# A change to a kernel

A Trainium2 kernel in Tile. Each change is traced through the code before it is run; then its result is given, and at the end why.

## The inputs

From the reference program:

~~~python
D_MODEL = 1024
BATCH = 1
SEQ = 256
DEPTH = 2
GRID_W = 64
CTX_LEN = 256
EPS = 1e-6
ROPE_BASE = 10000.0
MLA_HEADS = 8
MLA_NOPE = 64
MLA_ROPE = 32
MLA_V = 64
MLA_Q_RANK = 256
MLA_KV_RANK = 128
Q_BLOCK = 128
RET_HEADS = 4
RET_DK = 64
RET_DV = 128
RET_CHUNK = 128
GLA_HEADS = 4
GLA_DK = 64
GLA_DV = 128
GLA_GATE_RANK = 16
GLA_TAU = 16.0
GLA_CHUNK = 64
N_BRANCH = 3
BRANCH_W = 512
D_FF = 2816
N_EXPERTS = 8
TOP_K = 2
N_DENSE = (DEPTH + 1) // 2
N_MOE = DEPTH // 2
IN_SPLITS = (
    MLA_Q_RANK, MLA_KV_RANK, MLA_ROPE,
    RET_HEADS * RET_DK, RET_HEADS * RET_DK, RET_HEADS * RET_DV, RET_HEADS * RET_DV,
    GLA_HEADS * GLA_DK, GLA_HEADS * GLA_DK, GLA_HEADS * GLA_DV, GLA_HEADS * GLA_DV,
    2 * GLA_GATE_RANK,
    N_BRANCH * D_MODEL,
)
IN_TOTAL = sum(IN_SPLITS)
kernel_name = 'hybrid_mla_retnet_gla_moe_prefix_dit'
~~~

The reference program's inputs, by name, type and shape:

~~~text
x: float32 [1, 256, 1024]
c: float32 [1, 1024]
ctx: float32 [1, 256, 1024]
c_ctx: float32 [1024]
mod_w: float32 [2, 1024, 6144]
mod_b: float32 [2, 6144]
norm1_w: float32 [2, 1024]
norm2_w: float32 [2, 1024]
w_in: float32 [2, 1024, 6592]
mla_q_norm: float32 [2, 256]
mla_w_uq: float32 [2, 256, 768]
mla_kv_norm: float32 [2, 128]
mla_w_ukv: float32 [2, 128, 1024]
ret_decay_logit: float32 [2, 2, 4]
ret_norm_w: float32 [2, 512]
gla_w_gate: float32 [2, 2, 16, 256]
gla_b_gate: float32 [2, 2, 256]
gla_norm_w: float32 [2, 512]
w_branch: float32 [2, 3, 512, 1024]
w_out: float32 [2, 1024, 1024]
ffn_w_gate: float32 [1, 1024, 2816]
ffn_w_up: float32 [1, 1024, 2816]
ffn_w_down: float32 [1, 2816, 1024]
moe_router: float32 [1, 1024, 8]
moe_w_gate: float32 [1, 8, 1024, 2816]
moe_w_up: float32 [1, 8, 1024, 2816]
moe_w_down: float32 [1, 8, 2816, 1024]
final_norm_w: float32 [1024]
~~~

## The kernel

This version passes the check below. Parts that the changes do not touch are left out, as marked.

~~~python
from contextlib import ExitStack
import numpy as np
import concourse.bass as bass
import concourse.tile as tile
from concourse import mybir
F32 = mybir.dt.float32
F32R = mybir.dt.float32r
I32 = mybir.dt.int32
AF = mybir.ActivationFunctionType
OP = mybir.AluOpType
AX = mybir.AxisListType.X
D = 1024
KT = D // 128
CTX = 256
NT = 4
EPS = 1e-6
GRID_W = 64
IN_TOTAL = 6592
C_CQ, C_RQ, C_RK, C_RV, C_RG, C_GQ, C_GK, C_GV, C_GR, C_GZ, C_BG = (
    0, 416, 672, 928, 1440, 1952, 2208, 2464, 2976, 3488, 3520)
FF = 2816
NFT = FF // 128
NE = 8
MLA_SCALE = 96.0 ** -0.5
S1 = ((3, 2, 2), 5, 9)
S2 = ((15, 3, 2), 7, 3)
BIG = 4
AHEAD = 2
def _constants():
# ... lines 30 to 32 left out
    def put(name, a):
        a = np.asarray(a, f).reshape(128, -1)
        off[name] = (sum(c.shape[1] for c in cols), a.shape[1])
        cols.append(a)
    put("ident", np.eye(128))
    def angles(pos, half):
        inv = (f(10000.0) ** (-np.arange(half, dtype=f) / f(half))).astype(f)
        ang = pos.astype(f)[:, None] * inv[None, :]
        return np.cos(ang).astype(f), np.sin(ang).astype(f)
    mc, ms, rc, rs = [], [], [], []
    for t in range(2):
        pos = t * 128 + p
        cr, sr = angles(pos // GRID_W, 8)
        cc, sc = angles(pos % GRID_W, 8)
        mc.append(np.concatenate([cr, cr, cc, cc], 1))
        ms.append(np.concatenate([-sr, sr, -sc, sc], 1))
        c, s = angles(pos, 32)
        rc.append(np.concatenate([c, c], 1))
        rs.append(np.concatenate([-s, s], 1))
    put("sel2", (p[:, None] % 32) == np.arange(2)[None, :])
    put("mcos", np.concatenate(mc, 1))
    put("msin", np.concatenate(ms, 1))
    put("rcos", np.concatenate(rc, 1))
    put("rsin", np.concatenate(rs, 1))
    q = np.arange(256)
    put("dist", np.stack([q[None, :] - (k * 128 + p)[:, None] for k in range(2)], 1))
    s_, i_ = p[:, None], p[None, :]
    blk = i_ // 64
    same = (s_ // 64) == blk
    def rng(lo, hi):
        return ((s_ > lo) & (s_ <= hi)).astype(f)
    c = blk * 64 + 31
    fwd = [rng(-1, i_), rng(i_, 127), rng(c, i_) - rng(i_, c),
           np.where(i_ >= 64, rng(63, i_), rng(i_, 63))]
    def rng2(lo, hi):
        return ((s_ >= lo) & (s_ < hi)).astype(f)
    c = blk * 64 + 32
    bwd = [rng2(i_, 128), rng2(0, i_), rng2(i_, c) - rng2(c, i_),
           np.where(i_ < 64, rng2(i_, 64), rng2(64, i_))]
    put("gm0", np.concatenate(fwd, 1) / 16.0)
    put("gm1", np.concatenate(bwd, 1) / 16.0)
    put("mfb", np.concatenate([np.where(same, (i_ >= s_), 1.0), same & (i_ <= s_)], 1))
    put("upper", s_ < i_)
    put("iota", np.broadcast_to(np.arange(128), (128, 128)))
    put("iota4", np.broadcast_to(128 + np.arange(128) % 32, (128, 128)))
    e = np.arange(8)
    put("place", np.broadcast_to(e, (128, 8)))
    put("tie", np.broadcast_to(7 - np.arange(7), (128, 7)))
    cap = np.full(8, 128)
    cap[BIG] = 160
    put("cap", np.broadcast_to(cap, (128, 8)))
    put("elt", np.broadcast_to((e[None, :] < e[:, None]).reshape(1, 64), (128, 64)))
    return np.ascontiguousarray(np.concatenate(cols, 1)), off
CST, COFF = _constants()
class Kern:
    def __init__(s, tc, A, out, dbg=None):
        s.tc, s.nc, s.A, s.out, s.dbg = tc, tc.nc, A, out, dbg or {}
        s.n = 0
        s.sz = {}
        s.usage = False
        s.nw, s.every = 0, 0
        s.mload = s.mmm = None
    def t(s, pool, shape, dt=F32, tag=None, bufs=None):
        s.n += 1
        b4 = int(np.prod(shape[1:])) * 4
        o = s.sz.get(tag, (0, 0))
        s.sz[tag] = (max(b4, o[0]), max(bufs or 1, o[1]))
        kw = {} if bufs is None else {"bufs": bufs}
        return pool.tile(list(shape), dt, name=f"{tag}_{s.n}", tag=tag, **kw)
    def ps(s, tag):
        return s.t(s.pp, [128, 512], F32, tag, s.psb[tag])
    def dump(s, name, ap):
        if name in s.dbg:
            s.nc.sync.dma_start(s.dbg[name], ap)
    def cst(s, name, shape=None):
        return s.cm[name]
    def consts(s, pool, names):
        o0 = COFF[names[0]][0]
        o1 = sum(COFF[names[-1]])
        c = s.t(pool, [128, o1 - o0], F32, "c_" + names[0], 1)
        s.nc.gpsimd.dma_start(c, s.A["cst"][:, o0:o1])
        for n in names:
            o, w = COFF[n]
            s.cm[n] = c[:, o - o0:o - o0 + w]
    def region(s, name):
        return s.tc.tile_pool(name=f"{name}{s.n}", bufs=1, reuse_waits="tile")
    def load(s, out, in_):
        s.last = s.nc.sync.dma_start(out, in_).ins
    def copy(s, eng, out, in_):
        if eng == "a":
            s.nc.scalar.copy(out, in_)
        else:
            s.nc.vector.tensor_copy(out, in_)
    def split(s, hi, lo, src):
        s.nc.scalar.copy(hi, src)
        s.nc.vector.tensor_tensor(lo, src, hi.bitcast(F32), OP.subtract)
    def weight(s, src, scale=None, raws=None):
        a, b = src.shape[1], src.shape[2]
        hi = s.t(s.ring, [128, a, b], F32R, "wh", s.rb[1])
        lo = s.t(s.ring, [128, a, b], F32R, "wl", s.rb[2])
        st = (a + 1) // 2
        for k in range(0, a, st):
            n = min(st, a - k)
            raw = s.t(s.ring, [128, n, b], F32, "raw", s.rb[0])
            s.load(raw, src[:, k:k + n])
            if raws is not None:
                raws += [raw[:, j] for j in range(n)]
            if scale is None:
                s.split(hi[:, k:k + n], lo[:, k:k + n], raw)
            else:
                for j in range(n):
                    f = scale[:, k + j:k + j + 1]
                    s.nc.scalar.mul(hi[:, k + j], raw[:, j], f)
                    s.nc.vector.scalar_tensor_tensor(lo[:, k + j], raw[:, j], f, hi[:, k + j].bitcast(F32),
                                                     OP.mult, OP.subtract)
        return hi, lo
    def mm3(s, ps, l, r, first, last):
        m = s.nc.tensor.matmul
        m(ps, l[0], r[0], start=first, stop=False)
        m(ps, l[0], r[1], start=False, stop=False)
        m(ps, l[1], r[0], start=False, stop=last)
    def mmw(s, ps, items, first, last, wleft):
        m = s.nc.tensor.matmul
        ops = []
        for l, r in items:
            ops.append((l[0], r[0]))
            ops.append((l[0], r[1]) if wleft else (l[1], r[0]))
        for l, r in items:
            ops.append((l[1], r[0]) if wleft else (l[0], r[1]))
        for i, (l, r) in enumerate(ops):
            m(ps, l, r, start=first and i == 0, stop=last and i == len(ops) - 1)
    def rsqrt(s, out, v, n):
        s.nc.vector.tensor_scalar(v, v, EPS, None, OP.add)
        s.nc.gpsimd.tensor_tensor(out, v, s.mhalf[:, :n], OP.pow)
    def small(s, n, tag="sm"):
        return s.t(s.cp, [128, n], F32, f"{tag}{n}", 6)
    def start(s):
        nc, A = s.nc, s.A
        cp = s.cp
        s.cm = {}
        s.consts(cp, ["ident", "sel2"])
        s.ident = s.cst("ident")
        s.vrow = {}
        s.nrow = 0
        s.vcol = cp.tile([128, 128], F32, name="vcol")
        s.vectors(nc.scalar, ("c", "c_ctx"))
        th = cp.tile([128, 16], F32, name="th")
        nc.scalar.activation(th, s.vcol[:, 0:16], AF.Tanh, scale=0.5)
        nc.vector.scalar_tensor_tensor(th, th, 1.0, s.vcol[:, 0:16], OP.add, OP.mult)
        s.cond = cp.tile([128, KT, 32], F32, name="cond")
        nc.vector.memset(s.cond, 0.0)
        nc.vector.tensor_scalar(s.cond[:, :, 0:2], th.rearrange("p (s k) -> p k s", s=2), 0.5, None, OP.mult)
        s.mhalf = cp.tile([128, 8], F32, name="mhalf")
        nc.gpsimd.memset(s.mhalf, -0.5)
        s.one = cp.tile([128, 1], F32, name="one")
        nc.gpsimd.memset(s.one, 1.0)
        s.vectors(nc.scalar, ("norm1_w", "norm2_w"))
    def vectors(s, q, names):
        nc = s.nc
        rows = s.t(s.sb, [128, 128], F32, "t2", s.nt2)
        r0 = s.nrow
        for name in names:
            a = s.A[name]
            n = int(np.prod(a.shape)) // 128
            if len(a.shape) == 2:
                a = a.rearrange("l (r p) -> (l r) p", p=128)
            else:
                a = a.rearrange("(r p) -> r p", p=128)
            q.dma_start(rows[s.nrow - r0:s.nrow - r0 + n, :], a)
            s.vrow[name] = (s.nrow, n)
            s.nrow += n
        n = s.nrow - r0
        ps = s.ps("tr")
        nc.tensor.transpose(ps[:, :n], rows[:n], s.ident[:n, :n])
        nc.vector.tensor_copy(s.vcol[:, r0:r0 + n], ps[:, :n])
    def head_norms(s):
        s.vectors(s.nc.gpsimd, ("mla_q_norm", "mla_kv_norm", "ret_norm_w", "gla_norm_w"))
        s.hn = s.cp.tile([128, 16], F32, name="hn")
        r0 = s.vrow["ret_norm_w"][0]
        s.nc.vector.tensor_scalar(s.hn, s.vcol[:, r0:r0 + 16], 0.5, None, OP.mult)
    def vc(s, name, l, per):
        r = s.vrow[name][0] + l * per
        return s.vcol[:, r:r + per]
    def mod_start(s):
        nc = s.nc
        rows = s.t(s.sb, [96, 128], F32, "t2", s.nt2)
        nc.scalar.dma_start(rows, s.A["mod_b"].rearrange("l (r p) -> (l r) p", p=128))
        ps = s.ps("tr")
        nc.tensor.transpose(ps[:, :96], rows, s.ident[:96, :96])
        s.bcol = s.cp.tile([128, 2, 48], F32, name="bcol")
        nc.vector.tensor_copy(s.bcol, ps[:, :96].rearrange("p (l r) -> p l r", l=2))
        s.modc = [s.cp.tile([128, 48, 2], F32, name=f"modc{l}") for l in range(2)]
        s.mods = [(l, c) for l in range(2) for c in range(48) if (l, c) >= (0, 16)]
    def mod_load(s, raw, l, c, n):
        s.load(raw, s.A["mod_w"][l].rearrange("(k p) c -> p k c", p=128)[:, :, c * 128:(c + n) * 128])
        return l, c, n, raw
    def mod_mm(s, l, c, n, raw):
        nc = s.nc
        ps = s.ps("mm")
        w = n * 128
        for k in range(KT):
            j = 32 * (k % 4)
            nc.tensor.matmul(ps[j:j + 32, :w], s.cond[:, k, :], raw[:, k, :], start=(k < 4), stop=(k >= 4))
        part = s.t(s.sb, [128, 512], F32, "t2", s.nt2)
        nc.scalar.copy(part[:, :w], ps[:, :w])
        return l, c, n, part
    def mod_fin(s, l, c, n, part):
        nc = s.nc
        pt = s.ps("mm")
        for b in range(n):
            nc.tensor.matmul(pt[:, 2 * b:2 * b + 2], part[:, b * 128:(b + 1) * 128], s.cst("sel2"),
                             start=True, stop=True)
        nc.vector.tensor_tensor(s.modc[l][:, c:c + n, :], pt[:, :2 * n].rearrange("p (b s) -> p b s", b=n),
                                s.bcol[:, l, c:c + n].unsqueeze(2).to_broadcast([128, n, 2]), OP.add)
    def mod_acc(s, l, c, n, raw):
        v = s.nc.vector
        acc = s.t(s.sb, [128, 2, 128], F32, "mpart", 1)
        for st in range(2):
            v.tensor_scalar(acc[:, st], raw[:, 0], s.cond[:, 0, st:st + 1], None, OP.mult)
            for k in range(1, KT):
                v.scalar_tensor_tensor(acc[:, st], raw[:, k], s.cond[:, k, st:st + 1], acc[:, st], OP.mult, OP.add)
        return l, c, n, acc
    def mod_col(s, l, c, n, acc):
        nc = s.nc
        pt = s.ps("mm")
        for st in range(2):
            nc.tensor.matmul(pt[:, st:st + 1], acc[:, st], s.one, start=True, stop=True)
        nc.vector.tensor_scalar(s.modc[l][:, c], pt[:, 0:2], s.bcol[:, l, c:c + 1], None, OP.add)
    def tick(s):
        s.nw += 1
        if s.every and s.nw % s.every == 0:
            s.trickle()
    def trickle(s):
        ld, mm = s.mload, s.mmm
        s.mload = s.mmm = None
        if mm:
            s.mod_col(*mm)
        if ld:
            s.mmm = s.mod_acc(*ld)
        if s.mods:
            l, c = s.mods.pop(0)
            s.mload = s.mod_load(s.t(s.sb, [128, KT, 128], F32, "mraw", 1), l, c, 1)
    def mod_until(s, l, c):
        while any(x < (l, c) for x in [m[:2] for m in (s.mmm, s.mload) if m] + s.mods[:1]):
            s.trickle()
    def mod_scale(s, l, part, w, out=None, k0=0, k1=KT):
        out = s.t(s.cp, [128, KT, 2], F32, "cola", 2) if out is None else out
        n = k1 - k0
        s.nc.vector.scalar_tensor_tensor(out[:, k0:k1], s.modc[l][:, part * 8 + k0:part * 8 + k1], 1.0,
                                         w[:, k0:k1].unsqueeze(2).to_broadcast([128, n, 2]), OP.add, OP.mult)
        return out
    def mod_shift(s, l, part):
        return s.modc[l][:, part * 8:part * 8 + 8]
    def mod_rows(s, l, part, k, f=1.0, pool=None):
        nc = s.nc
        g = s.t(pool or s.rg, [128, 1024], F32, f"grow{k}", 1)
        for j in range(2):
            ps = s.ps("sc")
            for b in range(4):
                i = part * 8 + j * 4 + b
                nc.tensor.matmul(ps[:, b * 128:(b + 1) * 128], s.modc[l][:, i, k:k + 1].to_broadcast([128, 128]),
                                 s.ident, start=True, stop=True)
            nc.scalar.mul(g[:, j * 512:(j + 1) * 512], ps, f)
        return g
    def norm_xn(s, x, out):
        nc = s.nc
        v, r = s.small(1), s.small(1)
        nc.scalar.activation(out, x, AF.Square, scale=1.0 / 32.0, accum_out=v)
        s.rsqrt(r, v, 1)
        nc.vector.tensor_scalar(out, x, r, None, OP.mult)
        return r
    def norm_u(s, xn, tiles, a, b):
        u = s.u_tiles()
        for st in (1, 0):
            if (0 if st else 2) in tiles:
                for k in range(0, KT, 2):
                    s.u_part(u, xn, a, b, st, k)
        return u
    def u_tiles(s):
        return s.t(s.sb, [128, KT, 512], F32R, "uh", 1), s.t(s.sb, [128, KT, 512], F32R, "ul", 1)
    def u_part(s, u, xn, a, b, st, k0):
        nc = s.nc
        t0 = 0 if st else 2
        c = slice(t0 * 128, t0 * 128 + 256)
        ps = s.ps("tr")
        uf = s.t(s.sb, [128, 512], F32, "t2", s.nt2)
        for j in range(2):
            k, o = k0 + j, j * 256
            for t in range(2):
# ... lines 322 to 329 left out
        s.split(u[0][:, k0:k0 + 2, c], u[1][:, k0:k0 + 2, c], uf.rearrange("p (k c) -> p k c", k=2))
    def nat(s, chunks, n, act, tiles, evac, tag="mm"):
        kk = sum(c[3] for c in chunks)
        for t in tiles:
            ps = s.ps(tag)
            i = 0
            sl = slice(t * 128, (t + 1) * 128)
            for hi, lo, k0, nk in chunks:
                s.mmw(ps[:, :n], [((act[0][:, k0 + k, sl], act[1][:, k0 + k, sl]), (hi[:, k, :n], lo[:, k, :n]))
                                  for k in range(nk)], i == 0, i + nk == kk, False)
                i += nk
            evac(t, ps)
            s.tick()
    def tra(s, chunks, m0, M, act, c0, c1, ps=None):
        ps = s.ps("mm") if ps is None else ps
        kk = sum(c[3] for c in chunks)
        i = 0
        for hi, lo, k0, nk in chunks:
            s.mmw(ps[:M, c0:c1], [((hi[:, k, m0:m0 + M], lo[:, k, m0:m0 + M]),
                                   (act[0][:, k0 + k, c0:c1], act[1][:, k0 + k, c0:c1])) for k in range(nk)],
                  i == 0, i + nk == kk, True)
            i += nk
        s.tick()
        return ps
    def wcols(s, w, c0, n, scale=None, raws=None):
        K = w.shape[0] // 128
        v = w.rearrange("(k p) c -> p k c", p=128)
        step = min(K, max(1, 2048 // n))
        out = []
        for k0 in range(0, K, step):
            nk = min(step, K - k0)
            hi, lo = s.weight(v[:, k0:k0 + nk, c0:c0 + n], None if scale is None else scale[:, k0:k0 + nk], raws)
            out.append((hi, lo, k0, nk))
        return out
    def rope(s, x, nh, w, half, cos, sin):
        nc = s.nc
        g = w // (2 * half)
        a = s.t(s.sb, [128, 512], F32, "t2", s.nt2)[:, :nh * w].rearrange("p (h w) -> p h w", h=nh)
        b = s.t(s.sb, [128, 512], F32, "t2", s.nt2)[:, :nh * w].rearrange("p (h w) -> p h w", h=nh)
        cb = cos.unsqueeze(1).to_broadcast([128, nh, w])
        nc.vector.tensor_tensor(a, x, cb, OP.mult)
# ... lines 371 to 377 left out
    def s8(s, dt=F32, shape=(128, 4, 512)):
        return s.t(s.sb, shape, dt, "s8", s.ns8)
    def mla_in(s, l, u, TQ):
        nc, A = s.nc, s.A
# ... lines 382 to 385 left out
        def evac(t, ps):
            qq = t in TQ
            v, r = s.small(2), s.small(2)
            j = s.t(s.sb, [128, 512], F32, "t2", s.nt2)
            if qq:
                nc.scalar.activation(j[:, :256], ps[:, 0:256], AF.Square, scale=1.0 / 16.0, accum_out=v[:, 0:1])
# ... lines 392 to 394 left out
            s.rsqrt(r[:, lo:2], v[:, lo:2], 2 - lo)
            cn = s.t(s.sb, [128, 512], F32, "t2", s.nt2)
            if qq:
                nc.vector.tensor_scalar(cn[:, 0:256], ps[:, 0:256], r[:, 0:1], None, OP.mult)
            nc.vector.tensor_scalar(cn[:, 256:384], ps[:, 256:384], r[:, 1:2], None, OP.mult)
            kr = s.t(s.sb, [128, 1, 32], F32, "kr", NT)
            s.kr[t] = kr
            nc.scalar.copy(kr[:, 0], ps[:, 384:416])
# ... lines 403 to 413 left out
    def mla_up(s, l, TQ):
# ... lines 415 to 421 left out
        for t in range(NT):
            sl = slice(t * 128, (t + 1) * 128)
            if t in TQ:
                qn = s.t(s.rg, [128, 8, 96], F32, "qn", 2)
                for h0, nh in ((0, 5), (5, 3)):
                    ps = s.ps("mm")
                    n = nh * 96
                    i = 0
# ... lines 430 to 447 left out
            cs = (s.cqh[:, 2, sl], s.cql[:, 2, sl])
            ps = s.ps("mm")
            s.mm3(ps, cs, (hv[:, :, 0:64], lv[:, :, 0:64]), True, True)
            s.copy("v", kn[:, :, 0:64], ps.rearrange("p (h d) -> p h d", d=64))
            nc.gpsimd.tensor_copy(kn[:, :, 64:96], s.kr[t].to_broadcast([128, 8, 32]))
            ps = s.ps("mm")
            s.mm3(ps, cs, (hv[:, :, 64:128], lv[:, :, 64:128]), True, True)
            s.copy("a", vv[:, t], ps)
# ... lines 456 to 498 left out
    def silu_gate(s, l, c, o, u, TQ):
        nc = s.nc
        def evac(t, ps):
            th = s.t(s.sb, [128, 512], F32, "th", 4)
            nc.scalar.activation(th, ps, AF.Tanh, scale=0.5)
            nc.vector.scalar_tensor_tensor(th, th, 1.0, ps, OP.add, OP.mult)
            nc.vector.tensor_tensor(o[:, t], o[:, t], th, OP.mult)
        s.nat(s.wcols(s.A["w_in"][l], c, 512), 512, u, TQ, evac)
    def ret_in(s, l, u, TQ):
        nc, A = s.nc, s.A
        qkT = s.s8()
        def evac(t, ps):
            lo = 0 if t in TQ else 256
            x = s.t(s.sb, [128, 512], F32, "t2", s.nt2)
            s.copy("a", x[:, lo:], ps[:, lo:])
            if t >= 2:
                s.rope(x.rearrange("p (h d) -> p h d", d=64), 8, 64, 32,
                       s.cst("rcos")[:, (t - 2) * 64:(t - 1) * 64], s.cst("rsin")[:, (t - 2) * 64:(t - 1) * 64])
            pt = s.ps("tr")
            b0 = lo // 128
            for b in range(b0, 4):
                nc.tensor.transpose(pt[:, b * 128:(b + 1) * 128], x[:, b * 128:(b + 1) * 128], s.ident)
            s.copy("v", qkT[:, b0:, t * 128:(t + 1) * 128], pt[:, lo:].rearrange("p (b q) -> p b q", q=128))
        ch = s.wcols(A["w_in"][l], C_RQ, 512)
        for t in range(NT):
            lo = 0 if t in TQ else 256
            ps = s.ps("mm")
            i = 0
            for hi, lw, k0, nk in ch:
                for k in range(nk):
                    sl = slice(t * 128, (t + 1) * 128)
                    s.mm3(ps[:, lo:], (u[0][:, k0 + k, sl], u[1][:, k0 + k, sl]),
                          (hi[:, k, lo:], lw[:, k, lo:]), i == 0, i == KT - 1)
                    i += 1
            evac(t, ps)
            s.tick()
        return qkT
    def ret_decay(s):
        nc = s.nc
        x = s.cp.tile([128, 16], F32, name="rdl")
        src = s.A["ret_decay_logit"].rearrange("l d h -> (l d h)").unsqueeze(0).to_broadcast([128, 16])
        nc.gpsimd.dma_start(x, src)
        e = s.cp.tile([128, 16], F32, name="rde")
        nc.scalar.activation(e, x, AF.Abs)
        nc.scalar.activation(e, e, AF.Exp, scale=-1.0)
        nc.scalar.activation(e, e, AF.Ln, bias=1.0)
        s.lg = s.cp.tile([128, 16], F32, name="rlg")
        nc.vector.scalar_tensor_tensor(s.lg, x, 0.0, e, OP.min, OP.subtract)
        s.lgn = s.cp.tile([128, 16], F32, name="rlgn")
        nc.vector.tensor_scalar(s.lgn, s.lg, -1.0, None, OP.mult)
        s.lg256 = s.cp.tile([128, 16], F32, name="rl256")
        nc.vector.tensor_scalar(s.lg256, s.lg, 256.0, None, OP.mult)
    def ret_head_D(s, l, h):
# ... lines 552 to 555 left out
        D1 = s.t(s.rg, [128, 512], F32, "D", 3)
        tmp = s.t(s.sb, [128, 512], F32, "t2", s.nt2)
        nc.vector.tensor_scalar(tmp, d, 0.0, s.lg[:, f:f + 1], OP.max, OP.mult)
        nc.vector.tensor_scalar(D0, d, 0.0, s.lgn[:, b:b + 1], OP.min, OP.mult)
        nc.vector.tensor_tensor(D0, D0, tmp, OP.add)
        nc.scalar.activation(D0, D0, AF.Exp)
        nc.vector.scalar_tensor_tensor(D0, d, 0.0, D0, OP.is_equal, OP.add)
        t2 = s.t(s.sb, [128, 512], F32, "t2", s.nt2)
        nc.scalar.activation(D1, d, AF.Exp, bias=s.lg256[:, f:f + 1], scale=s.lg[:, f:f + 1])
        nc.scalar.activation(t2, d, AF.Exp, bias=s.lg256[:, b:b + 1], scale=s.lgn[:, b:b + 1])
        nc.gpsimd.tensor_tensor(D1, D1, t2, OP.add)
        return D0, D1
    def ret_core(s, l, qkT, rv, out, need_ctx):
        nc = s.nc
        T0 = 0 if need_ctx else 2
        for h in range(4):
# ... lines 572 to 577 left out
            for kts, q0, Dm, o in blocks:
                ps = s.ps("sc")
                for j, kt in enumerate(kts):
                    nc.tensor.matmul(ps[:, j * 256:(j + 1) * 256], kk[:, kt * 128:(kt + 1) * 128],
                                     qq[:, q0:q0 + 256], start=True, stop=True)
                nc.vector.scalar_tensor_tensor(Am[:, o:o + 2].rearrange("p a b -> p (a b)"), ps, 0.125, Dm,
                                               OP.mult, OP.mult)
            O = s.ps("sc")
            for t in range(T0, NT):
                srcs = [(0, 0), (1, 1)] if t < 2 else [(2, 0), (3, 1), (4, 2), (5, 3)]
                q0 = (t % 2) * 128
                for i, (a, kt) in enumerate(srcs):
                    nc.tensor.matmul(O[:, t * 128:(t + 1) * 128], Am[:, a, q0:q0 + 128],
                                     rv[:, kt, h * 128:(h + 1) * 128], start=(i == 0), stop=(i == len(srcs) - 1))
            n = NT - T0
            st, mv, r = s.t(s.sb, [128, 4, 6], F32, "bst", 2), s.t(s.sb, [128, 4, 2], F32, "bmv", 2), s.small(4)
            for t in range(T0, NT):
                nc.vector.bn_stats(st[:, t], O[:, t * 128:(t + 1) * 128])
                nc.vector.bn_aggr(mv[:, t], st[:, t])
            var = s.small(4)
            nc.vector.tensor_scalar(var[:, T0:], mv[:, T0:, 1], EPS, None, OP.add)
            nc.gpsimd.tensor_tensor(r[:, T0:], var[:, T0:], s.mhalf[:, :n], OP.pow)
            for t in range(T0, NT):
                sl = slice(t * 128, (t + 1) * 128)
                nc.vector.tensor_scalar(out[:, t, h * 128:(h + 1) * 128], O[:, sl], mv[:, t, 0:1], r[:, t:t + 1],
                                        OP.subtract, OP.mult)
    def yT(s, y, tiles):
        nc = s.nc
        yh = s.s8(F32R)
        yl = s.s8(F32R)
        for t in tiles:
            pt = s.ps("tr")
            for b in range(4):
                nc.tensor.transpose(pt[:, b * 128:(b + 1) * 128], y[:, t, b * 128:(b + 1) * 128], s.ident)
            sl = slice(t * 128, (t + 1) * 128)
            s.split(yh[:, :, sl], yl[:, :, sl], pt.rearrange("p (b q) -> p b q", q=128))
        return yh, yl
    def gla_in(s, l, u, TQ):
# ... lines 616 to 618 left out
        gz, wg = gzw[:, 0], gzw[:, 1]
        nc.gpsimd.memset(gz[32:33], 1.0)
        nc.gpsimd.memset(wg, 0.0)
        for d in range(2):
            nc.gpsimd.dma_start(wg[16 * d:16 * d + 16, 256 * d:256 * d + 256], A["gla_w_gate"][l, d])
        nc.gpsimd.dma_start(wg[32:33, :], A["gla_b_gate"][l].rearrange("d c -> (d c)").unsqueeze(0))
        ps = s.tra(s.wcols(A["w_in"][l], C_GZ, 32), 0, 32, u, 0, 512)
        s.copy("a", gz[0:32], ps[0:32])
        la, e = s.s8(), s.s8()
        for t in range(NT):
            ps = s.ps("mm")
            nc.tensor.matmul(ps, gz[:, t * 128:(t + 1) * 128], wg, start=True, stop=True)
            nc.scalar.activation(e[:, t], ps, AF.Abs)
# ... lines 632 to 647 left out
    def gla_states(s):
        S = []
        for d in range(2):
            S.append([])
            for p in range(2):
                S[d].append([])
                for v in range(2):
                    x = s.t(s.rg, [128, 256], F32, f"S{d}{p}{v}", 1)
                    s.nc.gpsimd.memset(x, 0.0)
                    S[d][p].append(x)
        return S
    def gla_core(s, la, gqk, gv, out, need_ctx):
        nc = s.nc
        S = s.gla_states()
# ... lines 662 to 665 left out
        def prep(t, d, q_on):
            r = []
            buf = s.s8(F32, (128, 2, 5, 128))
            for p in range(2):
# ... lines 670 to 676 left out
                q, k = gqk[:, p, sl], gqk[:, 2 + p, sl]
                dec = s.t(s.sb, [128, 1], F32, "gdec", 8)
                e = 127 if d == 0 else 0
                nc.gpsimd.tensor_copy(dec, ex[:, 0, e:e + 1])
                kk = buf[:, p, 0:2]
                qq = off = None
                if q_on:
# ... lines 684 to 688 left out
                    a, b = (slice(64, 128), slice(0, 64)) if d == 0 else (slice(0, 64), slice(64, 128))
                    nc.gpsimd.tensor_tensor(off[:, a], q[:, a], ex[:, 3, a], OP.mult)
                    nc.gpsimd.tensor_tensor(off[:, b], k[:, b], ex[:, 3, b], OP.mult)
                else:
                    nc.vector.tensor_tensor(kk[:, 0], k, ex[:, 1], OP.mult)
                r.append((qq, kk, off, dec))
            pre[t, d] = r
        def update(t, d):
# ... lines 697 to 718 left out
        def state(d):
            return None if seen[d] == 0 else [S[d][p][seen[d] % 2] for p in range(2)]
        def output(t, sts):
            am = s.t(s.rg, [128, 4, 128], F32, "gA", 1)
            v4 = lambda x: x.rearrange("p (h q) -> p h q", h=4)
            for g in range(2):
                X = s.ps("sc")
                pb = 64 * g
                for p in range(2):
# ... lines 728 to 735 left out
                    nc.tensor.matmul(X[64:128, o:o + 64], of[:, 64:128], of[:, 0:64], start=True, stop=True)
                ab = s.t(s.sb, [128, 512], F32, "t2", s.nt2).rearrange("p (h q) -> p h q", h=2)
                nc.vector.tensor_tensor(ab, X.rearrange("p (h q) -> p h q", h=2),
                                        s.cst("mfb").unsqueeze(1).to_broadcast([128, 2, 256]), OP.mult)
                nc.gpsimd.tensor_tensor(am[:, g::2], ab[:, :, 0:128], ab[:, :, 128:256], OP.add)
            O = s.ps("sc")
            for p in range(2):
# ... lines 743 to 749 left out
                for h in (2 * p, 2 * p + 1):
                    nc.tensor.matmul(O[:, h * 128:(h + 1) * 128], am[:, h], gv[:, t, h * 128:(h + 1) * 128],
                                     start=False, stop=True, skip_group_check=True)
            sq = s.t(s.sb, [128, 512], F32, "t2", s.nt2)
            nc.scalar.activation(sq, O, AF.Square, scale=128.0 ** -0.5)
            v, r = s.small(4), s.small(4)
# ... lines 756 to 784 left out
    def gates(s, l, i, half, u, c0):
        ths = []
        wg = s.wcols(s.A["w_in"][l], C_BG + i * 1024 + half * 512, 512)
        for m in range(4):
            ps = s.tra(wg, m * 128, 128, u, c0, 512)
            th = s.t(s.sb, [128, 512], F32, "th", 4)
            s.nc.scalar.activation(th[:, c0:], ps[:, c0:], AF.Tanh, scale=0.5)
            ths.append(th)
        return ths
    def branch(s, l, i, y, u, z, c0, scale, first, ths):
        nc, A = s.nc, s.A
        for half in range(2):
# ... lines 797 to 799 left out
            for m in range(4):
                th = ths[m]
                ps = s.tra(wb, m * 128, 128, y, c0, 512)
                zz = z[half][:, m, c0:]
                if first:
                    nc.vector.scalar_tensor_tensor(zz, th[:, c0:], 1.0, ps[:, c0:], OP.add, OP.mult)
                else:
                    nc.vector.scalar_tensor_tensor(th[:, c0:], th[:, c0:], 1.0, ps[:, c0:], OP.add, OP.mult)
                    nc.vector.tensor_tensor(zz, zz, th[:, c0:], OP.add)
    def zsplit(s, z, c0):
        zh, zl = [], []
        for half in range(2):
            h, lo = s.s8(F32R), s.s8(F32R)
            for m in range(4):
                s.split(h[:, m, c0:], lo[:, m, c0:], z[half][:, m, c0:])
            zh.append(h)
            zl.append(lo)
        return zh, zl
    def gated_add(s, x, ps, g):
        tmp = s.t(s.sb, [128, 512], F32, "t2", s.nt2)
        s.nc.vector.tensor_tensor(tmp, ps, g, OP.mult)
        s.nc.vector.tensor_tensor(x, x, tmp, OP.add)
    def out_proj(s, l, z, x, g, tiles):
        A = s.A
        zh, zl = z
        for half in range(2):
            w = s.wcols(A["w_out"][l], half * 512, 512)
            for t in tiles:
                sl = slice(t * 128, (t + 1) * 128)
                ps = s.ps("mm")
                for k in range(KT):
                    hi, lo, k0, nk = w[k // 4]
                    s.mm3(ps, (zh[k // 4][:, k % 4, sl], zl[k // 4][:, k % 4, sl]),
                          (hi[:, k - k0], lo[:, k - k0]), k == 0, k == KT - 1)
                s.gated_add(x[t][:, half * 512:(half + 1) * 512], ps,
                            g[0 if t >= 2 else 1][:, half * 512:(half + 1) * 512])
                s.tick()
    def ffn(s, v, x, g):
# ... lines 838 to 840 left out
        for f0, nf in [(0, 2)] + [(f, 4) for f in range(2, NFT, 4)]:
            hh, hl = s.s8(F32R), s.s8(F32R)
            for m in range(nf):
                if m % 2 == 0:
                    G = s.wcols(wg, (f0 + m) * 128, 256)
                    U = s.wcols(wu, (f0 + m) * 128, 256)
# ... lines 847 to 851 left out
                else:
                    pg = s.tra(G, o, 128, v, 0, 512)
                    pu = s.tra(U, o, 128, v, 0, 512)
                h = s.t(s.sb, [128, 512], F32, "t2", s.nt2)
                nc.scalar.activation(h, pg, AF.Silu)
                nc.vector.tensor_tensor(h, h, pu, OP.mult)
                s.split(hh[:, m], hl[:, m], h)
            W = [s.weight(dv[:, f0:f0 + nf, half * 512:(half + 1) * 512]) for half in range(2)]
# ... lines 860 to 863 left out
            for t, half in order:
                sl, cs = slice(t * 128, (t + 1) * 128), slice(half * 512, (half + 1) * 512)
                hi, lo = W[half]
                ps = s.ps("mm")
                for k in range(nf):
                    s.mm3(ps, (hh[:, k, sl], hl[:, k, sl]), (hi[:, k], lo[:, k]), k == 0, k == nf - 1)
                s.gated_add(x[t][:, cs], ps, g[0 if t >= 2 else 1][:, cs])
    def route(s, xn, x_tiles, a, b):
        nc, A = s.nc, s.A
        rw = s.rw
        lt = s.ps("sc")
        ub = s.s8(F32, (128, KT, 256))
        for k in range(KT):
            if k % 2 == 0:
                ps = s.ps("tr")
# ... lines 879 to 884 left out
            else:
                nc.scalar.activation(u, ps[:, o:o + 256], AF.Identity, bias=b[:, k, 0:1], scale=a[:, k, 0:1])
        for k in range(KT):
            nc.tensor.matmul(lt[:NE, :256], rw[:, k], ub[:, k], start=(k == 0), stop=(k == KT - 1))
        lts = s.t(s.rg, [NE, 256], F32, "lts", 1)
        nc.scalar.copy(lts, lt[:NE, :256])
# ... lines 891 to 893 left out
        L = s.t(s.rg, [128, 2, NE], F32, "lg", 1)
# ... lines 895 to 930 left out
    def order(s):
        nc = s.nc
        V, N = s.V, NE - 1
        W = s.W = s.t(s.hp, [128, 6, NE], F32, "W", 1)
# ... lines 935 to 953 left out
    def background(s):
        if s.bg:
            try:
                next(s.bg[0])
            except StopIteration:
                s.bg.pop(0)
    def finish(s):
        while s.bg:
            s.background()
    def onehots(s, iota, pos, gate, name):
        nc = s.nc
        OH, OHT = [], s.t(s.rg, [128, 256], F32R, name + "t", 2)
        gs = s.t(s.rg, [128, 1], F32, name + "g", 3)
        for i in range(2):
            oh = s.t(s.rg, [128, 128], F32R, name, 2)
            nc.vector.tensor_scalar(oh, iota, pos[:, i], None, OP.is_equal)
            OH.append(oh)
        yield OH, OHT, gs
        pt = s.ps("tr").bitcast(F32R)
# ... lines 973 to 980 left out
    def dispatch(s, st, pos, gate, extra):
        nc = s.nc
        st["extra"] = extra
        xh, xl = s.xs
        one = s.onehots(s.cst("iota"), pos, gate, "oh")
        OH, st["oht"], st["gs"] = next(one)
        if extra:
            one2 = s.onehots(s.cst("iota4"), pos, gate, "oi")
            OH2, st["oht2"], st["gs2"] = next(one2)
            u2 = st["u2"] = s.t(s.rg, [128, KT, 32], F32, "u2", 1)
            st["acc"] = s.s8(F32, (128, 2, 512))
        eu = s.s8(F32R, (128, 2, KT, 128))
        uh, ul = st["u"] = eu[:, 0], eu[:, 1]
        yield
        next(one)
        yield
        if extra:
            next(one2)
            yield
        for half in range(2):
            for oh, n in [(OH, 128)] + ([(OH2, 32)] if extra else []):
                ps = s.ps("sc")
                for i in range(2):
                    for x in (xh, xl):
                        nc.tensor.matmul(ps[:n], oh[i][:, :n], x[i][:, half * 512:(half + 1) * 512],
                                         start=(i == 0 and x is xh), stop=(i == 1 and x is xl))
                xg = s.t(s.sb, [128, 512], F32, "t2", s.nt2)
                nc.scalar.copy(xg[:n], ps[:n])
                yield
# ... lines 1010 to 1012 left out
                if n == 128:
                    uf = s.t(s.sb, [128, 512], F32, "t2", s.nt2).rearrange("p (q c) -> p q c", q=4)
                for q in range(4):
                    k = half * 4 + q
# ... lines 1017 to 1021 left out
    def moe_weights(s, n, expert):
        prev = None
        def down(wd, f0):
            for half in range(2):
                yield wd[:, f0:min(f0 + 4, NFT), half * 512:(half + 1) * 512]
        for p in range(n):
# ... lines 1028 to 1031 left out
            for f0 in range(0, NFT, 4):
                for m in range(2):
                    for k0 in range(0, KT, 4):
                        yield w[m][:, k0:k0 + 4, f0 * 128:min(f0 + 4, NFT) * 128]
                if prev:
# ... lines 1037 to 1039 left out
    def ahead(s, raws):
        while len(s.wq) <= AHEAD:
            src = next(s.wgen, None)
            if src is None:
                break
            r = []
            s.wq.append((s.weight(src, None, r), r))
        w, r = s.wq.pop(0)
        if raws is not None:
            raws += r
        return w
    def gate_up(s, st, f0):
# ... lines 1052 to 1056 left out
        for w in range(2):
            raws = [] if st["extra"] else None
            ps = s.ps("mm")
            for k0 in range(0, KT, 4):
                hi, lo = s.ahead(raws)
                s.mmw(ps[:, :n], [((u[0][:, k0 + k], u[1][:, k0 + k]), (hi[:, k, :n], lo[:, k, :n]))
                                  for k in range(4)], k0 == 0, k0 + 4 == KT, False)
            pss.append(ps)
            s.background()
            if raws:
                ps = s.ps("mm")
                for k in range(KT):
                    for m in range(nf):
                        nc.tensor.matmul(ps[32 * m:32 * m + 32, :128], st["u2"][:, k], raws[k][:, m * 128:(m + 1) * 128],
                                         start=(k == 0), stop=(k == KT - 1))
                x = s.t(s.rg, [128, 128], F32, "g2", 2)
                v = 32 * nf
                if ext:
                    nc.vector.tensor_tensor(x[:v], ext[0][:v], ps[:v, :128], OP.mult)
                else:
                    nc.scalar.activation(x[:v], ps[:v, :128], AF.Silu)
                ext.append(x)
        if ext:
            pt = s.ps("tr")
            nc.tensor.transpose(pt[:, :v], ext[1][:v], s.ident[:v, :v])
            h2 = s.t(s.rg, [128, 4, 32], F32, "h2", 2)
            nc.vector.tensor_copy(h2[:, :nf].rearrange("p m c -> p (m c)"), pt[:, :v])
        th = s.t(s.sb, [128, 512], F32, "t2", s.nt2)
        h = s.t(s.sb, [128, 512], F32, "t2", s.nt2)
        nc.scalar.activation(th[:, :n], pss[0][:, :n], AF.Silu)
        nc.vector.tensor_tensor(h[:, :n], th[:, :n], pss[1][:, :n], OP.mult)
        return st, f0, nf, h, h2 if ext else None
    def hidden(s, st, f0, nf, h, h2):
        nc = s.nc
        pt = s.ps("tr")
        for m in range(nf):
            nc.tensor.transpose(pt[:, m * 128:(m + 1) * 128], h[:, m * 128:(m + 1) * 128], s.ident)
        hb = s.t(s.rg, [128, 2, 4, 128], F32R, "hh", 3)
        hh, hl = hb[:, 0], hb[:, 1]
        s.split(hh[:, :nf], hl[:, :nf], pt[:, :nf * 128].rearrange("p (m c) -> p m c", c=128))
        return st, f0, nf, hh, hl, h2
    def down(s, st, f0, nf, hh, hl, h2):
# ... lines 1099 to 1101 left out
        for half in range(2):
# ... lines 1103 to 1107 left out
            if raws:
                ps = s.ps("mm")
                for k in range(nf):
                    nc.tensor.matmul(ps[32 * k:32 * k + 32, :], h2[:, k], raws[k], start=True, stop=True)
                a = st["acc"][:32 * nf, half]
                if f0 == 0:
                    nc.vector.tensor_copy(a, ps[:32 * nf])
                else:
                    nc.vector.tensor_tensor(a, a, ps[:32 * nf], OP.add)
        if f0 + nf == NFT:
# ... lines 1118 to 1123 left out
            if st["extra"]:
                a = st["acc"].rearrange("p a b -> p (a b)")
                nc.vector.tensor_scalar(a, a, st["gs2"], None, OP.mult)
    def combine(s, st, first):
        nc = s.nc
        yh, yl = st["y"]
        for i in range(2):
            sl = slice(i * 128, (i + 1) * 128)
            for half in range(2):
                ps = s.ps("mm")
                nc.tensor.matmul(ps, st["oht"][:, sl], yh[:, half], start=True, stop=False)
                nc.tensor.matmul(ps, st["oht"][:, sl], yl[:, half], start=False, stop=not st["extra"])
                if st["extra"]:
                    nc.tensor.matmul(ps, st["oht2"][:, sl].bitcast(F32), st["acc"][:, half], start=False, stop=True)
                av = s.acc[i][:, half * 512:(half + 1) * 512]
                if first:
                    nc.scalar.copy(av, ps)
# ... lines 1141 to 1179 left out
    def run(s, stop=None):
        tc, nc, A = s.tc, s.nc, s.A
        es = ExitStack()
        s.cp = es.enter_context(tc.tile_pool(name="const", bufs=1))
        s.pp = es.enter_context(tc.tile_pool(name="ps", bufs=1, space=bass.MemoryType.PSUM))
        s.psb = {"mm": 3, "tr": 2, "sc": 3}
        s.es = es
        with es:
            s.phase1()
            s.phase2()
    def pools(s, name, rb, nt2, ns8):
        es = ExitStack()
        s.sb = es.enter_context(s.tc.tile_pool(name="sb" + name, bufs=1, reuse_waits="tile"))
        s.ring = es.enter_context(s.tc.tile_pool(name="ring" + name, bufs=1, reuse_waits="tile"))
        s.rb, s.nt2, s.ns8 = rb, nt2, ns8
        return es
    def phase1(s):
        nc, A = s.nc, s.A
        with s.pools("1", *S1):
# ... lines 1199 to 1203 left out
            sh, w = s.mod_shift(0, 0), s.vc("norm1_w", 0, 8)
            a = s.t(s.cp, [128, KT, 2], F32, "cola", 2)
            pend = []
            for c in range(0, KT + 4, 2):
                if c < KT:
                    new = [s.mod_mm(*s.mod_load(s.s8(F32, (128, KT, 256)), 0, p + c, 2)) for p in (0, 8)]
                if 2 <= c <= KT:
                    for x in pend:
                        s.mod_fin(*x)
# ... lines 1213 to 1217 left out
            s.head_norms()
            s.every = 2
            with s.tc.issue_after(s.last):
                s.consts(s.cp, ["rcos", "rsin"])
                z = s.layer(0, u, list(range(NT)))
            s.xp = s.es.enter_context(s.tc.tile_pool(name="xres", bufs=1, side="right", reuse_waits="tile"))
            with s.region("ffn") as s.rg:
                with s.tc.issue_after(s.last):
                    x = s.load_x(s.xp)
                s.mod_until(0, 24)
                if s.usage: print("nw", s.nw, len(s.mods))
                g = [s.mod_rows(0, 2, k, 0.5) for k in range(2)]
                s.out_proj(0, z, x, g, list(range(NT)))
# ... lines 1231 to 1245 left out
            with s.region("out") as s.rg:
# ... lines 1247 to 1252 left out
                s.mb = s.mod_shift(1, 3)
        s.x, s.every = x, 0
    def phase2(s):
        nc, A = s.nc, s.A
        x = s.x
        with s.region("hold") as s.hp:
            s.consts(s.hp, ["upper", "iota", "iota4", "place", "tie", "cap", "elt"])
            s.ones = s.t(s.hp, [128, 128], F32, "ones", 1)
            nc.gpsimd.memset(s.ones, 1.0)
            s.identr = s.t(s.hp, [128, 128], F32R, "identr", 1)
            nc.vector.tensor_copy(s.identr, s.ident)
            s.rw = s.t(s.hp, [128, KT, NE], F32, "rw", 1)
            nc.gpsimd.dma_start(s.rw, A["moe_router"][0].rearrange("(k p) e -> p k e", p=128))
            g = s.mod_rows(1, 5, 0, pool=s.hp)
            s.moe(x)
            with s.pools("4", (1, 1, 1), 2, 2), s.region("fin") as s.rg:
                for i in range(2):
                    nc.vector.tensor_tensor(s.acc[i], s.acc[i], g, OP.mult)
                    nc.vector.tensor_tensor(x[2 + i], x[2 + i], s.acc[i], OP.add)
                fw = s.t(s.rg, [128, 1024], F32, "fw", 1)
                nc.gpsimd.dma_start(fw, A["final_norm_w"].unsqueeze(0).to_broadcast([128, 1024]))
                o = s.norm_all(x, (2, 3))
                for i in range(2):
# ... lines 1276 to 1279 left out
    def load_ctx(s, x):
        xt = s.s8(F32, (128, 2, 1024))
        s.load(xt, s.A["ctx"][0].rearrange("(t p) c -> p t c", p=128))
        x[0], x[1] = xt[:, 0], xt[:, 1]
    def load_x(s, pool=None):
        x = {}
        s.load_ctx(x)
        xt = s.s8(F32, (128, 2, 1024)) if pool is None else s.t(pool, [128, 2, 1024], F32, "xres", 1)
        s.load(xt, s.A["x"][0].rearrange("(t p) c -> p t c", p=128))
        x[2], x[3] = xt[:, 0], xt[:, 1]
        return x
    def norm_all(s, x, tiles):
        xn = {}
        for t in tiles:
            if t % 2 == 0:
                xt = s.s8(F32, (128, 2, 1024))
            xn[t] = xt[:, t % 2]
            s.norm_xn(x[t], xn[t])
        return xn
    def moe(s, x):
        nc = s.nc
        xx = s.t(s.hp, [128, 2, 2, 1024], F32R, "xsplit", 1)
        s.xs = xh, xl = [xx[:, 0, 0], xx[:, 0, 1]], [xx[:, 1, 0], xx[:, 1, 1]]
        at = s.t(s.hp, [128, 2, 1024], F32, "acc", 1)
        s.acc = [at[:, 0], at[:, 1]]
        with s.pools("2", *S2), s.region("moe") as s.rg:
# ... lines 1306 to 1310 left out
            def start(p):
                st = {}
                W, c = (s.V, NE - 1) if p == 0 else (s.W, p)
                s.bg.append(s.dispatch(st, W[:, 2:4, c:c + 1], W[:, 0:2, c:c + 1], p == BIG))
                return st
# ... lines 1316 to 1336 left out
        W = s.W
# ... lines 1338 to 1347 left out
        def value(i, hi, why):
            return nc.values_load(ci[0:1, i, 0:1], min_val=0, max_val=hi, skip_runtime_bounds_check_because=why)
# ... lines 1350 to 1370 left out
_INS = ['x', 'c', 'ctx', 'c_ctx', 'mod_w', 'mod_b', 'norm1_w', 'norm2_w', 'w_in', 'mla_q_norm', 'mla_w_uq',
# ... lines 1372 to 1374 left out
def kernel(**inputs):
# ... lines 1376 to 1379 left out
    for name in _INS + ["cst"]:
# ... lines 1381 to 1384 left out
        A[name] = nc.dram_tensor(f"in_{name}_dram", a.shape, mybir.dt.from_np(a.dtype), kind="ExternalInput").ap()
    out = nc.dram_tensor("out_0_dram", (1, 256, 1024), F32, kind="ExternalOutput").ap()
# ... lines 1387 to 1391 left out
~~~

## The check

Each version is built for the chip and then run in the instruction-level simulator with its race detector on. The run must end, and the outputs must be finite and agree with the reference within bounds. A version can fail by a data race, a semaphore race, a deadlock, NaN or inf, wrong values, a read of memory that it has not written, or a refusal by the build. The simulator fills memory that was never written with NaN and refuses most reads of bytes that still belong to an earlier tile. Tile gives a tile its slot at its first write; tiles of one tag take their slots in the order in which the code first writes them, while other ready work may be reordered; a deadlock over slots is found when the kernel is built.

## Change 1, to the kernel above

~~~diff
--- before.py
+++ after.py
@@ -90,7 +90,7 @@
         s.n = 0
         s.sz = {}
         s.usage = False
-        s.nw, s.every = 0, 0
+        s.nw, s.every, s.macc = 0, 0, []
         s.mload = s.mmm = None
     def t(s, pool, shape, dt=F32, tag=None, bufs=None):
         s.n += 1
@@ -179,9 +179,11 @@
         th = cp.tile([128, 16], F32, name="th")
         nc.scalar.activation(th, s.vcol[:, 0:16], AF.Tanh, scale=0.5)
         nc.vector.scalar_tensor_tensor(th, th, 1.0, s.vcol[:, 0:16], OP.add, OP.mult)
-        s.cond = cp.tile([128, KT, 32], F32, name="cond")
-        nc.vector.memset(s.cond, 0.0)
-        nc.vector.tensor_scalar(s.cond[:, :, 0:2], th.rearrange("p (s k) -> p k s", s=2), 0.5, None, OP.mult)
+        s.cond = cp.tile([128, KT, 2], F32, name="cond")
+        s.cond32 = s.t(s.sb, [128, KT, 32], F32, "th", 4)
+        nc.vector.memset(s.cond32, 0.0)
+        nc.vector.tensor_scalar(s.cond, th.rearrange("p (s k) -> p k s", s=2), 0.5, None, OP.mult)
+        nc.vector.tensor_copy(s.cond32[:, :, 0:2], s.cond)
         s.mhalf = cp.tile([128, 8], F32, name="mhalf")
         nc.gpsimd.memset(s.mhalf, -0.5)
         s.one = cp.tile([128, 1], F32, name="one")
@@ -222,6 +224,7 @@
         s.bcol = s.cp.tile([128, 2, 48], F32, name="bcol")
         nc.vector.tensor_copy(s.bcol, ps[:, :96].rearrange("p (l r) -> p l r", l=2))
         s.modc = [s.cp.tile([128, 48, 2], F32, name=f"modc{l}") for l in range(2)]
+        nc.gpsimd.memset(s.modc[1], 0.0)
         s.mods = [(l, c) for l in range(2) for c in range(48) if (l, c) >= (0, 16)]
     def mod_load(s, raw, l, c, n):
         s.load(raw, s.A["mod_w"][l].rearrange("(k p) c -> p k c", p=128)[:, :, c * 128:(c + n) * 128])
@@ -232,7 +235,7 @@
         w = n * 128
         for k in range(KT):
             j = 32 * (k % 4)
-            nc.tensor.matmul(ps[j:j + 32, :w], s.cond[:, k, :], raw[:, k, :], start=(k < 4), stop=(k >= 4))
+            nc.tensor.matmul(ps[j:j + 32, :w], s.cond32[:, k, :], raw[:, k, :], start=(k < 4), stop=(k >= 4))
         part = s.t(s.sb, [128, 512], F32, "t2", s.nt2)
         nc.scalar.copy(part[:, :w], ps[:, :w])
         return l, c, n, part
@@ -246,18 +249,21 @@
                                 s.bcol[:, l, c:c + n].unsqueeze(2).to_broadcast([128, n, 2]), OP.add)
     def mod_acc(s, l, c, n, raw):
         v = s.nc.vector
-        acc = s.t(s.sb, [128, 2, 128], F32, "mpart", 1)
-        for st in range(2):
+        acc = s.t(s.sb, [128, 2, 128], F32, "mpart", 2)
+        for st in range(1 if (l, c) >= (1, 16) else 2):
             v.tensor_scalar(acc[:, st], raw[:, 0], s.cond[:, 0, st:st + 1], None, OP.mult)
             for k in range(1, KT):
                 v.scalar_tensor_tensor(acc[:, st], raw[:, k], s.cond[:, k, st:st + 1], acc[:, st], OP.mult, OP.add)
         return l, c, n, acc
-    def mod_col(s, l, c, n, acc):
+    def mod_col(s, items):
         nc = s.nc
         pt = s.ps("mm")
-        for st in range(2):
-            nc.tensor.matmul(pt[:, st:st + 1], acc[:, st], s.one, start=True, stop=True)
-        nc.vector.tensor_scalar(s.modc[l][:, c], pt[:, 0:2], s.bcol[:, l, c:c + 1], None, OP.add)
+        for i, (l, c, n, acc) in enumerate(items):
+            for st in range(1 if (l, c) >= (1, 16) else 2):
+                nc.tensor.matmul(pt[:, 2 * i + st:2 * i + st + 1], acc[:, st], s.one, start=True, stop=True)
+        for i, (l, c, n, acc) in enumerate(items):
+            m = 1 if (l, c) >= (1, 16) else 2
+            nc.vector.tensor_scalar(s.modc[l][:, c, :m], pt[:, 2 * i:2 * i + m], s.bcol[:, l, c:c + 1], None, OP.add)
     def tick(s):
         s.nw += 1
         if s.every and s.nw % s.every == 0:
@@ -266,14 +272,17 @@
         ld, mm = s.mload, s.mmm
         s.mload = s.mmm = None
         if mm:
-            s.mod_col(*mm)
+            s.macc.append(mm)
+        if len(s.macc) > (1 if s.mods or ld else 0):
+            s.mod_col(s.macc)
+            s.macc = []
         if ld:
             s.mmm = s.mod_acc(*ld)
         if s.mods:
             l, c = s.mods.pop(0)
             s.mload = s.mod_load(s.t(s.sb, [128, KT, 128], F32, "mraw", 1), l, c, 1)
     def mod_until(s, l, c):
-        while any(x < (l, c) for x in [m[:2] for m in (s.mmm, s.mload) if m] + s.mods[:1]):
+        while any(x < (l, c) for x in [m[:2] for m in s.macc + [m for m in (s.mmm, s.mload) if m]] + s.mods[:1]):
             s.trickle()
     def mod_scale(s, l, part, w, out=None, k0=0, k1=KT):
         out = s.t(s.cp, [128, KT, 2], F32, "cola", 2) if out is None else out
~~~

### Trace

1. The diff, hunk by hunk.
 - `__init__`: adds the Python list `s.macc`.
 - `start`: `s.cond` shrinks to [128, 8, 2]. `s.cond32` [128, 8, 32] comes from `s.sb`, tag "th", bufs 4.
 - `mod_start`: Pool memset of `s.modc[1]` [128, 48, 2].
 - `mod_mm`: the stationary operand becomes `s.cond32[:, k, :]`.
 - `mod_acc`: tag "mpart" goes from 1 buffer to 2, and for (l, c) >= (1, 16) only st = 0 is computed.
 - `mod_col`: takes a list; up to two items share one "mm" bank, columns 2i and 2i+1.
 - `trickle` / `mod_until`: batching through `s.macc`, which is included in the loop condition.

2. The small `cond`. `s.cond` is written by `nc.vector.tensor_scalar(s.cond, th.rearrange("p (s k) -> p k s", s=2), 0.5, ...)`. The input view is [128, 8, 2], equal to the output. Its readers are the copy into `cond32[:, :, 0:2]` and `s.cond[:, k, st:st + 1]` in `mod_acc` with k up to 7 and st up to 1, all in range. Among the printed lines the only one that needs 32 columns is `mod_mm`, which now uses `cond32`.

3. Bytes of `cond32`. The memset writes all 256 columns, then `tensor_copy(s.cond32[:, :, 0:2], s.cond)` overwrites two of each 32. Both are on Vector, and Tile tracks the overlap. In `mod_mm` the stationary operand is [128, 32] as before, the moving operand is raw [128, w], and the output is `ps[j:j + 32, :w]` with j = 0, 32, 64, 96. Rows 2 to 31 of each quadrant come from zeros, so `sel2` (p % 32 equal to 0 or 1) still picks the right sums. The operand is SBUF F32, legal for TensorE.

4. Does pool `s.sb` exist when `start` runs? The call is among the omitted lines of phase1, but `start` calls `s.vectors`, which already allocates `s.t(s.sb, ..., "t2", s.nt2)`. The pool must therefore be open. The local `th = cp.tile(...)` belongs to `cp`, so it does not share the tag's slots.

5. Can the "th" tag deadlock? Four slots. `cond32` takes the first. Its readers are the `mod_mm` matmuls, and the printed calls are in the c loop, c = 0, 2, 4, 6, for p + c in both halves, before `s.layer(0, ...)`. The later "th" tiles come from `silu_gate` and `gates`.
 `gates` holds four at once, so the fourth may need slot 0 and waits for the last `mod_mm` matmul. That matmul depends on weight loads and `cond32` only, never on a later "th". `cond32` is never read afterwards, so its bytes are not read stale. A smaller first tile in a tag is harmless, since slots are sized to the maximum (2048 B here, against 1024 B).

6. The modulation pipeline by hand. `s.mods` has 32 + 48 = 80 items. Call them A, B, C, and so on.
 - Trickle 1: load A.
 - Trickle 2: `mod_acc` A in mpart slot 0, load B.
 - Trickle 3: macc = [A], threshold 1, no column. `mod_acc` B in slot 1, load C.
 - Trickle 4: macc = [A, B], length 2 > 1, `mod_col` runs. Then `mod_acc` C is written to slot 0, whose readers (the A matmuls) were traced just before.
 - A middle trip repeats the period of two.
 The third accumulator always follows the `mod_col` that frees the first, so two buffers suffice. The matmuls wait on A and B, which Vector has already been given. "mraw" stays at one buffer: the acc reads of a raw tile precede the next load in code order.

7. The end of the list. When the last item Z has been popped, the next trickle sees ld = Z, so the threshold is still 1. It either holds [Y] or flushes [X, Y]. The following trickle has ld None and mm = Z, so the threshold is 0 and everything flushes. Z gets its column on the same trickle as before. With an empty list, 0 > 0 is false, so `mod_col` is not called with no items.

8. Does `mod_until` stop, and not too early? Its list covers `s.macc`, `mmm`, `mload` and `mods[:1]`. For `mod_until(0, 24)`, item (0, 23) may sit alone in macc while mmm is (0, 24). The condition is true, one more trickle appends (0, 24) and flushes both, and the loop ends. While mods is nonempty each trickle pops one, and afterwards step 7 drains the rest. A reader that leans on tick counts without `mod_until` would lag by one trickle; phase1 and layer are partly left out, so that cannot be shown.

9. PSUM of `mod_col`. Matmuls write columns 0, 1, 2, 3 of one bank, each `start=True, stop=True`. Does the second start harm the first result? The Trainium skill's PSUM page says `first_mm` clears bits over the bank and quadrants, not data, and nothing accumulates here, so column 0 stays intact. The Vector reads `pt[:, 2 * i:2 * i + m]` cover only written columns: m = 1 reads column 2i alone. All matmuls precede all reads in code, and Tile orders same-bank pairs of engines.

10. "mm" slots: three. `ffn` holds `pg` while `pu` is made, and `every = 2` fires one trickle per two ticks, so at most one `mod_col` tile joins. `mod_col` is now called at most as often as before and releases its tile by its own Vector reads, which also need `bcol`. No new cycle.

11. Skipped st = 1 columns. For c >= 16 of layer 1, `acc[:, 1]` is neither written nor read. `modc[1][:, c, 1]` keeps the memset's 0. Readers such as `mod_scale` take both columns, giving (0 + 1) * w, which is finite. Is st = 1 needed as a value? It is the context stream: `t0 = 0 if st else 2`. Layer 1 parts 0 and 1 (c < 16) remain complete for context keys and values. Part 2 multiplies the output projection, with `g[0 if t >= 2 else 1]`; the final output is tiles 2 and 3. Part 5 uses `mod_rows(1, 5, 0, ...)`, and `route` uses `b[:, k, 0:1]`. The layer 1 calls in phase1 and the remaining lines of dispatch are left out, but the printed MoE lines use index 0. Layer 0 keeps both columns.

12. The Pool memset of `modc[1]`: SBUF target, legal for Pool. The later Vector writes overlap it, and Tile makes a semaphore for that write-after-write. It is traced before the first layer-1 column is appended.

13. Space. `cp` loses 8 * 30 * 4 = 960 B; "mpart" adds 2 * 128 * 4 = 1024 B. "th" is already four slots in pool 1 through `silu_gate`. Net +64 B per partition in phase 1, less in phase 2. The full total cannot be formed from the printed lines.

14. Weighing. No step reached a failure. The riskiest new access is the late flush of `s.macc` before `mod_rows` and `mod_scale` read `modc`; it is closed by `s.macc + [...]` in `mod_until`. Next is the idle context half, closed by the memset and by the (1, 16) bound. A small residue remains in the omitted calls and the 64 B. The forecast is that it passes.

Verdict before the run: it passes the check (chance of passing: 87 in 100).

### Result

The version passed the check.

## Why change 1 passed

A near version read memory that it had not written, or went out of bounds:

~~~text
RuntimeError: Attempt to read data for sbuf tensor modc1_105 (id: 20) accessed memory that's partially uninitialized
~~~

From that version to this one:

~~~diff
--- before.py
+++ after.py
@@ -225,4 +225,5 @@
         nc.vector.tensor_copy(s.bcol, ps[:, :96].rearrange("p (l r) -> p l r", l=2))
         s.modc = [s.cp.tile([128, 48, 2], F32, name=f"modc{l}") for l in range(2)]
+        nc.gpsimd.memset(s.modc[1], 0.0)
         s.mods = [(l, c) for l in range(2) for c in range(48) if (l, c) >= (0, 16)]
     def mod_load(s, raw, l, c, n):
~~~

The easiest place to break is the column that the change stops computing. For `(l, c) >= (1, 16)`, `mod_acc` and `mod_col` handle only st = 0, and the write goes to `s.modc[l][:, c, :m]` with m = 1. Column 1 of `s.modc[1]` for c = 16 to 47 therefore has no other writer in the printed lines.

Some reads still take both columns: `mod_scale` reads `s.modc[l][:, part * 8 + k0:part * 8 + k1]` whole. `nc.gpsimd.memset(s.modc[1], 0.0)` gives those bytes a finite value before any column is written. The near version differs by that line alone, and it failed with "modc1_105 ... partially uninitialized". The message names the tensor, not the reader; a `mod_scale` call on layer 1 is likely. The rule comes from the check: a read of memory never written can fail a version, even where the result is unused.

The zeros are harmless because st = 1 is the context stream (`t0 = 0 if st else 2`) and the final output comes from `x[2 + i]`. Parts 0 and 1 of layer 1, c < 16, keep both columns.

The batching holds at `mod_until(0, 24)` because the pairs start at (0, 16), so (0, 23) is flushed on the trickle that moves (0, 24) into `mmm`. The scan of `s.macc` would matter only for a bound that splits a pair. The two "mpart" slots cover the pair held until `mod_col`.

On a chip. No chip run of this version is shown, and a pass in the simulator leaves that open.

The trace in hindsight. The forecast was right. Step 11 decided it: the skipped columns keep the memset's 0 and both-column readers stay finite. Step 14 ranked this second, behind the `s.macc` flush.

Step 8, "item (0, 23) may sit alone in macc", is false. Items pair in order from (0, 16), so (0, 22) and (0, 23) flush together, on the trickle that moves (0, 24) into `mmm`; `mod_until(0, 24)` needs no "one more trickle". For the same reason step 14's "it is closed by `s.macc + [...]`" is false for this bound: the pairing closes it, and the scan changes nothing there.

Step 5, "depends on weight loads and `cond32` only", is false. The matmul also needs an "mm" slot from `s.ps("mm")`, which earlier `nc.scalar.copy(part[:, :w], ps[:, :w])` reads and the Vector reads in `mod_fin` free.

Steps 4, 8, 10, 11 and 13 rested partly on left-out lines. The pass of the check settles the context columns, the slots and the 64 B of growth.

To carry over. When a change stops computing part of a tile, list every read that still takes the whole slice, and check both that some line writes those bytes first and that their value reaches no needed output.
